# A change to a kernel

A Trainium2 kernel in raw Bass. Each change is traced through the code before it is run; then its result is given, and at the end why.

## The inputs

From the reference program:

~~~python
D_MODEL = 1024
BATCH = 1
SEQ = 256
DEPTH = 2
N_HEADS = 16
N_KV_HEADS = 4
HEAD_DIM = D_MODEL // N_HEADS
KV_GROUP = N_HEADS // N_KV_HEADS
QKV_DIM = (N_HEADS + 2 * N_KV_HEADS) * HEAD_DIM
SCALE = HEAD_DIM ** -0.5
GRID_W = 64
ROPE_THETA = 10000.0
ROPE_AXIS_DIM = HEAD_DIM // 2
Q_BLOCK = 128
WINDOW = 128
N_MIXERS = 2
N_REL_BUCKETS = 32
REL_MAX_DIST = 128
N_GROUPS = 4
EXPERTS_PER_GROUP = 4
N_EXPERTS = N_GROUPS * EXPERTS_PER_GROUP
TOP_K_IN_GROUP = 2
D_EXPERT = D_MODEL // 2
NORM_EPS = 1e-6
NEG_INF = -1e30
kernel_name = 'hybrid_axial_window_gqa_hier_moe_encoder'
_drawn_inputs = setup_inputs
def setup_inputs(seed: int = 0) -> dict:
    key = jax.random.key(seed)
    ks = jax.random.split(key, 16)
    f32 = jnp.float32
    nrm = lambda k, shape, scale: jax.random.normal(k, shape, f32) * scale
    return {
        'x': nrm(ks[0], (BATCH, SEQ, D_MODEL), 1.0),
        'ln_mix': 1.0 + nrm(ks[1], (DEPTH, D_MODEL), 0.02),
        'w_qkv': nrm(ks[2], (DEPTH, D_MODEL, QKV_DIM), D_MODEL ** -0.5),
        'q_norm': 1.0 + nrm(ks[3], (DEPTH, HEAD_DIM), 0.02),
        'k_norm': 1.0 + nrm(ks[4], (DEPTH, HEAD_DIM), 0.02),
        'w_o': nrm(ks[5], (DEPTH, N_HEADS * HEAD_DIM, D_MODEL), (N_HEADS * HEAD_DIM) ** -0.5),
        'rel_bias': nrm(ks[6], (N_HEADS, N_REL_BUCKETS), 0.5),
        'sinks': nrm(ks[7], (DEPTH // N_MIXERS, N_HEADS), 0.5),
        'ln_ffn': 1.0 + nrm(ks[8], (DEPTH, D_MODEL), 0.02),
        'w_group': nrm(ks[9], (DEPTH, D_MODEL, N_GROUPS), D_MODEL ** -0.5),
        'w_expert': nrm(ks[10], (DEPTH, D_MODEL, N_EXPERTS), D_MODEL ** -0.5),
        'w1': nrm(ks[11], (DEPTH, N_EXPERTS, D_MODEL, D_EXPERT), D_MODEL ** -0.5),
        'w3': nrm(ks[12], (DEPTH, N_EXPERTS, D_MODEL, D_EXPERT), D_MODEL ** -0.5),
        'w2': nrm(ks[13], (DEPTH, N_EXPERTS, D_EXPERT, D_MODEL), D_EXPERT ** -0.5),
    }
def setup_inputs(seed=0):
    import zlib
    import numpy as np
    out = dict(_drawn_inputs(seed))
    spreads = {}
    factors = {'ln_mix': 8.0, 'q_norm': 3.485, 'k_norm': 8.0, 'sinks': 8.0}
    for name, (base, spread) in spreads.items():
        noise = np.random.default_rng([zlib.crc32(name.encode()), seed]).standard_normal(out[name].shape)
        drawn = base * np.exp(spread * noise) if base else spread * noise
        out[name] = __import__('jax').numpy.asarray(drawn.astype(out[name].dtype))
    for name, factor in factors.items():
        out[name] = (out[name] * factor).astype(out[name].dtype)
    return out
~~~

## The kernel

This version passes the check below. Parts that the changes do not touch are left out, as marked.

~~~python
from contextlib import ExitStack
import concourse.bass as bass
import numpy as np
from concourse import mybir
F32 = mybir.dt.float32
I32 = mybir.dt.int32
ALU = mybir.AluOpType
ACT = mybir.ActivationFunctionType
AX = mybir.AxisListType.X
P = 128
D = 1024
SEQ = 256
TT = SEQ // P
KB = D // P
DEPTH = 2
# ... lines 16 to 22 left out
GROUPS, PER_GROUP = 4, 4
EXPERTS = GROUPS * PER_GROUP
DE = 512
FB = DE // P
PAIRS = EXPERTS // 2
# ... lines 28 to 31 left out
LOGITS = GROUPS + EXPERTS
REL = 2 * SEQ
STEPS = 2 * TT
SLICES = 2 * STEPS
DUOS = 2 * SLICES
def shape_constants():
    i = np.arange(P)
    ident = np.eye(P, dtype=np.float32)
    before = (i[:, None] < i[None, :]).astype(np.float32)
    slot = np.broadcast_to(np.arange(SLOTS, dtype=np.float32), (P, SLOTS))
    place_no = slot + np.float32(1.0)
    group = np.broadcast_to(np.arange(EXPERTS, dtype=np.float32) // PER_GROUP, (P, EXPERTS))
    half = HD // 4
# ... lines 45 to 49 left out
    table = np.concatenate([ident, ident[:, ::-1], before, slot, place_no, group, rope], 1).astype(np.float32)
# ... lines 51 to 61 left out
def encoder(nc, x, ln_mix, w_qkv, q_norm, k_norm, w_o, rel_bias, sinks, ln_ffn, w_group, w_expert,
            w1, w3, w2, table, spread, out):
    with ExitStack() as ctx:
        def sb(name, shape, dt=F32):
            return ctx.enter_context(nc.sbuf_tensor(name, shape, dt))
        def sem(name):
            return ctx.enter_context(nc.semaphore(name))
        x_sb = sb("x_sb", [P, TT, D])
# ... lines 70 to 74 left out
        ones = sb("ones", [P, P])
        ropet = sb("ropet", [P, 2, 2, TT, HD])
        wr = sb("wr", [P, KB, LOGITS])
        gqk = sb("gqk", [P, DEPTH, 2, HD])
        gains = sb("gains", [P, 2 * DEPTH, KB])
        next_gains = sb("next_gains", [P, DEPTH, KB])
        sink = sb("sink", [P, HEADS])
        stat = sb("stat", [P, 133])
        posm = sb("posm", [P, TT, EXPERTS])
        comb = sb("comb", [P, TT, EXPERTS])
        flag = sb("flag", [P, DEPTH], I32)
        ps = ctx.enter_context(nc.psum_tensor("ps", [P, 8, 512], F32))
# ... lines 87 to 90 left out
        before, o = consts[:, o:o + P], o + P
        slot_no, o = consts[:, o:o + SLOTS], o + SLOTS
        place_no, o = consts[:, o:o + SLOTS], o + SLOTS
        group_no, o = consts[:, o:o + EXPERTS], o + EXPERTS
# ... lines 95 to 99 left out
        def ring_w13(which, kh):
            return w13_view(ring[:, 2 * which + kh, :])
        def ring_w2(kh):
            return w2_view(ring[:, 4 + kh, :])
        wqkv = [attw[:, u, :].rearrange("p (k f) -> p k f", k=KB) for u in range(3)]
        wo = attw[:, 3:5, :].rearrange("p u f -> p (u f)").rearrange("p (b f) -> p b f", b=KB)
        def odd_w13(which, kh):
            return w13_view(attw[:, 2 * which + kh, :])
        def odd_w2(kh):
            return ring_w2(1) if kh else w2_view(attw[:, 4, :])
# ... lines 110 to 115 left out
        prob = attw[:, 1, 2048:4096].rearrange("p (b h k) -> p b h k", b=4, h=2)
# ... lines 117 to 121 left out
        mix_rows = ring[0:DEPTH * KB, 5, 0:128]
        ffn_rows = ring[0:DEPTH * KB, 5, 128:256]
# ... lines 124 to 126 left out
        SMALL = 2 * DEPTH * HD + HEADS
# ... lines 128 to 138 left out
        rt = [work[:, 3584 + 32 * n:3616 + 32 * n] for n in range(14)]
# ... lines 140 to 149 left out
        rc = stat[:, 119:127].rearrange("p (b h) -> p b h", b=4)
# ... lines 151 to 160 left out
        bias_written, out_written = sem("bias_written"), sem("out_written")
# ... lines 162 to 165 left out
                                                             sem("rstd_ready"))
        xt_done, xt_copied = sem("xt_done"), sem("xt_copied")
        qkv_done, sq_done, hms_ready, hms_log, hroot_ready = (sem("qkv_done"), sem("sq_done"), sem("hms_ready"), sem("hms_log"),
                                                              sem("hroot_ready"))
        qkn_ready, turned, turn_copied = sem("qkn_ready"), sem("turned"), sem("turn_copied")
        scored, max_ready, exp_done, rc_ready = sem("scored"), sem("max_ready"), sem("exp_done"), sem("rc_ready")
        p_ready, p1_ready = sem("p_ready"), sem("p1_ready")
# ... lines 173 to 179 stand in the diff
        dve_step, act_step = sem("dve_step"), sem("act_step")
        half_squared, base_ready, tile_log, tile_root, tile_rstd = (sem("half_squared"), sem("base_ready"), sem("tile_log"),
                                                                    sem("tile_root"), sem("tile_rstd"))
        pg0_built, wo_half_used = sem("pg0_built"), sem("wo_half_used")
        ident_landed, rows_landed, small_spread = sem("ident_landed"), sem("rows_landed"), sem("small_spread")
        next_gains_landed = sem("next_gains_landed")
        class MoeSems:
# ... lines 187 to 206 left out
        main = MoeSems("m_", 0)
        extra = [MoeSems(f"x{L}_", 1) for L in range(DEPTH)]
        extra_landed = [sem(f"extra_landed{L}") for L in range(DEPTH)]
        first_banks = (6, 1, 7, 0)
        next_banks = (0, 6, 7, 6)
        def sum_bank(tt, half):
            return (4, 2)[tt] + half
        w1v = w1.rearrange("l (q e) (p h k) f -> l q h e p k f", e=2, h=2, p=P)
        w3v = w3.rearrange("l (q e) (p h k) f -> l q h e p k f", e=2, h=2, p=P)
        w2v = w2.rearrange("l (q e) (p h k) f -> l q h e p k f", e=2, h=2, p=P)
        def duo_place(u):
            step, b = divmod(u, 4)
# ... lines 219 to 225 stand in the diff
            eng.wait_ge(flag_ready, L + 1)
            return eng.value_load(flag[0:1, L:L + 1], min_val=0, max_val=1)
        block = ctx.enter_context(nc.Block())
        @block.sync
        def _(sp):
            def load_wqkv(L, u):
                c = (NQ, 0, 512)[u]
# ... lines 233 to 236 left out
                else:
                    sp.dma_start(wqkv[u], src).then_inc(wq_landed[u - 1], 16)
            def load_wkv(L, kq):
                src = w_qkv[L].rearrange("(k p) f -> p k f", p=P)[:, 2 * kq:2 * kq + 2, NQ:NQ + 512]
                sp.dma_start(wqkv[0][:, 2 * kq:2 * kq + 2, :], src).then_inc(wkv_landed[kq], 16)
            def load_router(L):
                sp.dma_start(wr[:, :, 0:GROUPS], w_group[L].rearrange("(k p) g -> p k g", p=P)).then_inc(wr_landed, 16)
                sp.dma_start(wr[:, :, GROUPS:LOGITS], w_expert[L].rearrange("(k p) g -> p k g", p=P)).then_inc(wr_landed, 16)
            def load_wo(L, a):
                wov = w_o[L].rearrange("(a c j d) f -> c d a j f", a=2, c=2, j=4)
                for c in range(2):
                    sp.dma_start(wo[HD * c:HD * c + HD, 4 * a:4 * a + 4, :], wov[c, :, a]).then_inc(wo_landed, 16)
            def load_unit(L, pair, u, landed, dst=None):
# ... lines 250 to 252 left out
                for e in range(2):
                    sp.dma_start(dst[:, e], view[L, pair, u % 2, e]).then_inc(landed, 16)
# ... lines 255 to 260 left out
            def load_over(L, i):
                n = PAIRS * L + i
                load_pair = load_odd if i % 2 else load_even
                def load_last():
                    sp.wait_ge(main.w2_used, 3 * n + 3)
                    load_unit(L, i + 1, 5, last_landed)
                for u in range(4):
                    if (i == 2 and u == 2) or (i >= 3 and u == 1):
                        load_last()
                    if i + 2 < PAIRS:
                        sp.wait_ge(main.w13_used, 4 * n + u + 1)
                        load_pair(L, i + 2, (u,))
                if i + 2 < PAIRS:
                    sp.wait_ge(main.w2_used, 3 * n + 1)
# ... lines 275 to 278 left out
            sp.dma_start(x_sb[:, 0, :], xv[:, 0, :]).then_inc(x_landed[0], 16)
            for kq in range(4):
                load_wkv(0, kq)
            sp.dma_start(x_sb[:, 1, :], xv[:, 1, :]).then_inc(x_landed[1], 16)
            sp.dma_start(ffn_rows, ln_ffn.rearrange("l (k p) -> (l k) p", p=P)).then_inc(rows_landed, 16)
            sp.dma_start(rel_rows, rel_bias).then_inc(rows_landed, 16)
            sp.dma_start(spread_sb, spread).then_inc(spread_landed, 16)
# ... lines 286 to 290 left out
            sp.wait_ge(bias_written, 16)
            load_unit(0, 0, 5, last_landed)
            for L in range(DEPTH):
                n = PAIRS * (L + 1)
                sp.wait_ge(qkv_done, 6 * (L + 1))
                load_odd(L, 1, (2,))
                load_router(L)
                if L == 0:
                    sp.dma_start(next_gains[:, :, :], ln_ffn.rearrange("l (p k) -> p l k", p=P)).then_inc(next_gains_landed, 16)
                if L:
                    sp.wait_ge(max_ready, DUOS * (L + 1))
                    load_unit(L, 0, 5, last_landed)
                sp.wait_ge(pv_done, SLICES * (L + 1))
                load_odd(L, 1, (0, 1))
                sp.wait_ge(wo_half_used, L + 1)
                load_odd(L, 1, (3,))
                sp.wait_ge(wo_done, 4 * (L + 1))
# ... lines 308 to 310 left out
                if L + 1 < DEPTH:
                    sp.wait_ge(main.w13_used, 4 * n - 3)
                    load_wqkv(L + 1, 0)
                    sp.wait_ge(main.w13_used, 4 * n - 2)
                    load_wqkv(L + 1, 1)
                    sp.wait_ge(main.w13_used, 4 * n - 1)
                    load_wqkv(L + 1, 2)
                    sp.wait_ge(main.w13_used, 4 * n)
                    sp.wait_ge(main.w2_used, 3 * n - 2)
                    for a in range(2):
                        load_wo(L + 1, a)
                with sp.If(more_rounds(sp, L) > 0):
                    with sp.Fori(0, ROUNDS - 1) as r:
                        with sp.Fori(0, PAIRS) as i:
                            sp.wait_ge(extra[L].w2_used, r * (3 * PAIRS) + 3 * i + 1)
                            for u in range(6):
                                load_unit(L, i, u, extra_landed[L])
                    sp.wait_ge(extra[L].scattered, (ROUNDS - 1) * PAIRS)
                if L + 1 < DEPTH:
# ... lines 330 to 343 stand in the diff
            pool.dma_start(bias_dram, bias_rows).then_inc(bias_written, 16)
            def scale_probs(L, u):
                pool.wait_ge(rc_ready, DUOS * L + u + 1)
                for h in range(1 if shared(u) else 2):
                    last = pool.tensor_scalar(prob[:, u % 4, h, :], prob[:, u % 4, h, :], rc[:, u % 4, h:h + 1], None, ALU.mult)
                last.then_inc(p_ready, 1)
            def load_bias(u):
                b = u % 4
                tt, h = duo_place(u)
                if u >= 4:
                    pool.wait_ge(max_ready, DUOS + u - 3)
# ... lines 355 to 357 left out
            for u in range(DUOS):
                scale_probs(0, u)
            pool.wait_ge(bias_written, 16)
            pool.wait_ge(qkv_done, 6 * (DEPTH - 1) + 1)
            for u in range(4):
                load_bias(u)
            for u in range(DUOS):
                if u + 4 < DUOS:
# ... lines 366 to 368 left out
        def _(act):
            act.dma_start(ident, table[:, 0:P]).then_inc(ident_landed, 16)
            act.dma_start(mix_rows, ln_mix.rearrange("l (k p) -> (l k) p", p=P)).then_inc(turn_landed, 16)
            for n, row in enumerate((q_norm, k_norm)):
                act.dma_start(small_rows[:, P * n:P * n + P].rearrange("p (l d) -> p l d", l=DEPTH),
                              row.unsqueeze(0)).then_inc(small_landed, 16)
            act.dma_start(small_rows[:, 2 * P:SMALL], sinks).then_inc(small_landed, 16)
            act.dma_start(consts[:, P:TABLE], table[:, P:TABLE]).then_inc(table_landed, 16)
            def square_x(L):
                for tt in range(TT):
# ... lines 379 to 386 stand in the diff
                                   accum_out=ssq[:, tt:tt + 1]).then_inc(squared, 1)
                act.wait_ge(ms_ready, L + 1)
                act.activation(log, ms, ACT.Ln).then_inc(ms_log, 1)
                act.wait_ge(ms_log, L + 1)
                act.activation(root, log, ACT.Exp, scale=-0.5).then_inc(root_ready, 1)
            def square_tile(L, tt):
                n = TT * L + tt
                for half in range(2):
                    part = x_sb[:, tt, 512 * half:512 * half + 512]
# ... lines 396 to 407 left out
                    act.copy(ps[:, sum_bank(tt, half), :], part).then_inc(seeded, 1)
            def scale_tile(L, tt):
# ... lines 410 to 413 left out
                bank = sum_bank(tt, 0)
                seeds = ps[:, bank:bank + 2, :].rearrange("p h f -> p (h f)").rearrange("p (q k) -> p k q", k=KB)
                act.activation(x_sb[:, tt, :].rearrange("p (k q) -> p k q", k=KB), seeds, ACT.Copy,
                               scale=rstd[:, tt:tt + 1]).then_inc(x_scaled, 1)
            for L in range(DEPTH):
# ... lines 419 to 432 left out
                def copy_k():
                    act.wait_ge(turned, 5 * L + 1)
                    act.copy(kT.rearrange("p a t -> p (a t)"), ps[:, 6, :]).then_inc(turn_copied, 1)
                def copy_q(n):
                    a, tt = divmod(n, 2)
                    act.wait_ge(turned, 5 * L + 2 + n)
                    act.copy(qT[:, a, tt].rearrange("p j q -> p (j q)"),
                             ps[:, (7, 6, 4, 5)[n], :]).then_inc(turn_copied, 1)
                def exps(u):
                    act.wait_ge(max_ready, DUOS * L + u + 1)
                    if u >= 4:
                        act.wait_ge(pt_done, DUOS * L + u - 3)
                    tt, h0 = duo_place(u)
                    for h in range(2):
                        src, scale = ((ps[:, u % 4, 256 * h:256 * h + 256], q_scale[:, tt, h0 + h:h0 + h + 1]) if L == 0 else
                                      (prob[:, u % 4, h, :], 1.0))
                        last = act.activation(prob[:, u % 4, h, :], src, ACT.Exp, bias=nb[:, u % 2, h:h + 1],
# ... lines 450 to 454 left out
                def copy_probs(u):
                    v, c = divmod(u, 2)
                    act.wait_ge(pt_done, DUOS * L + u + 1)
                    if v >= 2:
                        act.wait_ge(pv_done, SLICES * L + v - 1)
                    act.copy(pT[v % 2][:, c],
                             ps[:, 6, :].rearrange("p (t q) -> p t q", t=TT)).then_inc(pt_copied, 1)
                for g in range(4):
                    square_heads(g)
                    if g == 3:
                        copy_k()
                    inverse_head_rms(g)
                    if L == 0 and g == 1:
                        act.wait_ge(bias_made, 1)
                        act.copy(bias_rows, ps[0:HEADS, 3, 0:REL]).then_inc(bias_copied, 1)
                copy_q(0)
                exps(0)
# ... lines 472 to 479 stand in the diff
                for u in range(4, DUOS):
                    if u == 7:
                        copy_q(2)
                    copy_probs(u - 2)
                    if u == 10:
                        copy_q(3)
                    exps(u)
# ... lines 487 to 490 left out
                copy_probs(DUOS - 2)
                copy_probs(DUOS - 1)
# ... lines 493 to 495 left out
                for n in range(2):
                    act.wait_ge(exp_in, 2 * L + n + 1)
                    if n == 0:
                        act.activation(rt[8][:, 0:TT * GROUPS], rt[8][:, 0:TT * GROUPS], ACT.Exp).then_inc(exp_out, 1)
                    else:
                        act.activation(rt[9][:, 0:TT], rt[9][:, 0:TT], ACT.Exp).then_inc(exp_out, 1)
                def moe_pair(m, R, i, last=False):
# ... lines 503 to 506 left out
                    for kh in range(2):
                        act.wait_ge(m.ht_done, 2 * n + kh + 1)
                        act.copy(hT[:, 2 * kh:2 * kh + 2, :].rearrange("p k s -> p (k s)"),
                                 ps[:, 6 + kh, 0:2 * P]).then_inc(m.ht_copied, 1)
                    act.wait_ge(m.pc_turned, n + 1)
                    act.copy(pcT, ps[:, 1, 0:P]).then_inc(m.pct_copied, 1)
                    for half in range(2):
# ... lines 514 to 517 left out
                        for e in range(2):
                            to, of = SLOTS * (2 + e), SLOTS * (2 * e + 1)
                            ins = act.copy(y_sb[to:to + SLOTS, 512 * half:512 * half + 512], ps[of:of + SLOTS, half, :])
                        if last and half == 0:
                            ins.then_inc(m.y1_half, 1)
                    ins.then_inc(m.y1_copied, 1)
                with act.Fori(0, PAIRS - 1) as i:
                    moe_pair(main, L, i)
                moe_pair(main, L, PAIRS - 1, last=True)
                with act.If(more_rounds(act, L) > 0):
                    with act.Fori(0, ROUNDS - 1) as r:
                        with act.Fori(0, PAIRS - 1) as i:
# ... lines 530 to 535 stand in the diff
                    act.wait_ge(main.scattered, PAIRS * (L + 1))
                    act.copy(x_sb[:, 1, 512:D], ps[:, sum_bank(1, 1), :]).then_inc(moe_out_act, 1)
        @block.vector
        def _(dve):
            steps = [0]
            def step(ins):
                steps[0] += 1
                ins.then_inc(dve_step, 1)
                dve.wait_ge(dve_step, steps[0])
            dve.memset(ones[:, :], 1.0)
            dve.memset(rel_t[BUCKETS:BUCKETS + 1, :], NEG).then_inc(consts_set, 1)
            dve.wait_ge(gains_turned, 1)
            dve.tensor_copy(gains[:, 0:DEPTH, :].rearrange("p n k -> p (n k)"), ps[:, 0, 0:DEPTH * KB]).then_inc(gains_ready, 1)
            dve.wait_ge(gains_ready, 1)
            def copy_small():
                dve.wait_ge(small_spread, 1)
                dve.tensor_copy(gqk.rearrange("p l w d -> p w l d"),
                                ps[:, 2, 0:2 * P].rearrange("p (w l d) -> p w l d", w=2, l=DEPTH))
                step(dve.tensor_copy(sink[:, :], ps[:, 2, 2 * P:SMALL]))
            def copy_rows():
                dve.wait_ge(gains_turned, 2)
                dve.tensor_copy(gains[:, DEPTH:2 * DEPTH, :].rearrange("p n k -> p (n k)"), ps[:, 3, 0:DEPTH * KB])
# ... lines 558 to 571 left out
            def mean_square(L):
                dve.wait_ge(squared, TT * (L + 1))
                dve.tensor_scalar(ms, ssq, 1.0 / D, EPS, ALU.mult, ALU.add).then_inc(ms_ready, 1)
            def inverse_rms(L):
# ... lines 576 to 578 left out
                dve.scalar_tensor_tensor(rstd, near, 1.5, root, ALU.add, ALU.mult).then_inc(rstd_ready, 1)
                dve.wait_ge(rstd_ready, L + 1)
            def start_mean_square(L, tt):
                n = TT * L + tt
                dve.wait_ge(half_squared, 2 * n + 1)
                dve.tensor_scalar(base[:, tt:tt + 1], first_sum[:, tt:tt + 1], 1.0 / D, EPS, ALU.mult, ALU.add).then_inc(base_ready, 1)
            def tile_inverse_rms(L, tt):
# ... lines 586 to 589 left out
                dve.scalar_tensor_tensor(at(ms), at(second_sum), 1.0 / D, at(base), ALU.mult, ALU.add)
# ... lines 591 to 593 left out
                dve.scalar_tensor_tensor(at(rstd), at(near), 1.5, at(root), ALU.add, ALU.mult).then_inc(tile_rstd, 1)
                dve.wait_ge(tile_rstd, n + 1)
            def copy_xt(L, tt):
                for kh in range(2):
                    dve.wait_ge(xt_done, 8 * L + 2 * tt + kh + 1)
                    g = gains[:, L, 4 * kh:4 * kh + 4].unsqueeze(2).broadcast_to([P, 4, P])
                    dve.tensor_tensor(xT[:, 4 * kh:4 * kh + 4, P * tt:P * tt + P],
                                      ps[:, 4 + 2 * tt + kh, :].rearrange("p (k q) -> p k q", k=4), g,
                                      ALU.mult).then_inc(xt_copied, 1)
            def copy_xr(L, tt, kh):
                dve.wait_ge(xt_done, 8 * L + 4 + 2 * tt + kh + 1)
                g = gains[:, L + DEPTH, 4 * kh:4 * kh + 4].unsqueeze(2).broadcast_to([P, 4, P])
                dve.tensor_tensor(xr[tt][:, 4 * kh:4 * kh + 4, :],
                                  ps[:, 6 * tt + kh, :].rearrange("p (k q) -> p k q", k=4), g, ALU.mult).then_inc(xt_copied, 1)
            def head_norm(L, g, only=None):
# ... lines 609 to 621 left out
                def mean_squares():
                    dve.wait_ge(sq_done, 6 * L + g + 1)
                    step(dve.tensor_reduce(hs[:, 0:nh], sq[:, 0:w].rearrange("p (h d) -> p h d", h=nh), AX, ALU.add))
                    dve.tensor_scalar(hm[:, 0:nh], hs[:, 0:nh], ms_r2[:, tt:tt + 1], EPS, ALU.mult, ALU.add).then_inc(hms_ready, 1)
# ... lines 626 to 636 left out
                def add_rotated():
                    if part and slot >= 2:
                        dve.wait_ge(turned, 5 * L + slot)
                    dve.tensor_tensor(dst, shaped(t1), shaped(t2), ALU.add).then_inc(qkn_ready, 1)
                def inverse_norms():
# ... lines 642 to 644 left out
                    step(dve.scalar_tensor_tensor(hn[:, 0:nh], hn[:, 0:nh], 1.5, hr[:, 0:nh], ALU.add, ALU.mult))
# ... lines 646 to 662 left out
                for n, do in enumerate(parts):
# ... lines 664 to 676 left out
            def duo_max(L, u):
                bank = ps[:, u % 4, :].rearrange("p (h k) -> p h k", h=2)
                dve.wait_ge(scored, DUOS * L + u + 1)
                if L == 0:
                    step(dve.tensor_reduce(mx[:, u % 2, :], bank, AX, ALU.max))
# ... lines 682 to 688 left out
                if u >= 4:
                    dve.wait_ge(pt_done, DUOS * L + u - 3)
                for h in range(2):
                    ins = dve.tensor_tensor_reduce(prob[:, b, h, :], bank[:, h, :], bias_sb[b][:, h, :], SCALE,
                                                   sink[:, h0 + h:h0 + h + 1], ALU.add, ALU.max, mx[:, u % 2, h:h + 1])
                step(ins)
                dve.tensor_scalar(nb[:, u % 2, :], mx[:, u % 2, :], -1.0, None, ALU.mult).then_inc(max_ready, 1)
            def invert_sum(L, u):
                dve.wait_ge(exp_done, DUOS * L + u + 1)
                total = sm[:, u % 2, :]
                if L == 1:
                    step(dve.tensor_tensor(rs[:, u % 2, :], total, se[:, u % 2, :], ALU.add))
                    total = rs[:, u % 2, :]
# ... lines 702 to 711 stand in the diff
                if s == 0:
                    dve.wait_ge(qkv_done, 6 * (L + 1))
                dve.tensor_copy(oT[:, 4 * a:4 * a + 4, P * tt:P * tt + P],
# ... lines 715 to 722 stand in the diff
            at_e = top_at[:, 8 * TT:16 * TT].rearrange("p (t w) -> p t w", t=TT)
# ... lines 724 to 737 stand in the diff
                dve.wait_ge(sel_ready, TT * L + tt + 1)
            def place(L, tt):
                dve.wait_ge(pos_done, TT * L + tt + 1)
                step(dve.scalar_tensor_tensor(posm[:, tt, :], ps[:, 0, 64 + E * tt:64 + E * tt + E], 1.0, sel[:, tt, :], ALU.add, ALU.mult))
                places = place_no.unsqueeze(1).broadcast_to([P, PER_GROUP, SLOTS])
# ... lines 743 to 748 stand in the diff
            def weigh_choice_in(L):
                dve.tensor_tensor(eg, lg8[:, :, 0:GROUPS], top_g[:, :, 0:1].broadcast_to([P, TT, GROUPS]), ALU.subtract)
                dve.tensor_tensor(e12.unsqueeze(2), top_e[:, :, 1:2], top_e[:, :, 0:1], ALU.subtract)
                step(dve.tensor_tensor(oh2, sel, oh1, ALU.subtract))
                step(dve.tensor_tensor(eg, eg, rstd.unsqueeze(2).broadcast_to([P, TT, GROUPS]), ALU.mult))
                dve.tensor_tensor(e12, e12, rstd, ALU.mult).then_inc(exp_in, 2)
                dve.wait_ge(exp_in, 2 * L + 2)
            def weigh_choice(L):
                dve.wait_ge(exp_out, 2 * L + 2)
                dve.tensor_scalar(second_w, e12, 1.0, None, ALU.add)
                step(dve.tensor_reduce(sum_g, eg, AX, ALU.add))
# ... lines 760 to 762 left out
                dve.tensor_tensor(oh1, oh1, first_w.unsqueeze(2).broadcast_to([P, TT, E]), ALU.mult)
                step(dve.tensor_tensor(oh2, oh2, second_w.unsqueeze(2).broadcast_to([P, TT, E]), ALU.mult))
                step(dve.tensor_tensor(comb[:, :, :], oh1[:, :, :], oh2[:, :, :], ALU.add))
            def experts(t, n, count):
                return t[:, :, n:n + count] if isinstance(n, int) else t[:, :, bass.ds(n, count)]
            def spread_over(t, n, count):
                return experts(t, n, count).unsqueeze(3).broadcast_to([P, TT, count, SLOTS])
# ... lines 770 to 776 left out
            def copy_gathered(L, m, G, q, bank):
                dve.wait_ge(m.gathered, QUARTERS * G + q + 1)
                g = next_gains[:, L, 2 * q:2 * q + 2].unsqueeze(2).broadcast_to([P, 2, 2 * P])
                dve.tensor_tensor(xg[:, 2 * q:2 * q + 2, :], ps[:, bank, :].rearrange("p (k c) -> p k c", k=2), g,
                                  ALU.mult).then_inc(m.xg_copied, 1)
            def moe_pair(L, m, R, i, group, j, first=False, last=False):
                n = PAIRS * R + i
                G = GROUPS * R + group
                if not first:
                    dve.wait_ge(m.pc_turned, n)
                dve.wait_ge(m.pg_built, (GROUPS + m.credit) * R + group + m.credit + 1)
# ... lines 788 to 794 left out
                for kh in range(2):
                    part = slice(2 * kh, 2 * kh + 2)
                    dve.tensor_tensor(h[:, part], h[:, part], ps[:, 7, :].rearrange("p (q k) -> p k q", k=FB)[:, part],
                                      ALU.mult).then_inc(m.h_ready, 1)
                if j and not last:
                    for q in range(QUARTERS):
                        copy_gathered(L, m, G + 1, q, next_banks[q])
# ... lines 802 to 812 left out
            def first_group(L, m, R):
                dve.wait_ge(next_gains_landed, 16)
                for q, bank in enumerate(first_banks):
                    copy_gathered(L, m, GROUPS * R, q, bank)
            def moe_round(L, m, R, first):
                moe_pair(L, m, R, 0, 0, 0, first=first)
                with dve.Fori(0, GROUPS - 1) as g:
                    moe_pair(L, m, R, 2 * g + 1, g, 1)
                    moe_pair(L, m, R, 2 * g + 2, g + 1, 0)
                moe_pair(L, m, R, PAIRS - 1, GROUPS - 1, 1, last=True)
            for L in range(DEPTH):
# ... lines 824 to 833 left out
                if L == 0:
                    make_rotary_tables()
                    copy_rows()
                else:
                    step(dve.tensor_tensor(gqk[:, L, 1, :], gqk[:, L, 1, :], gqk[:, L, 0, :], ALU.mult))
                for g in range(4):
                    head_norm(L, g)
# ... lines 841 to 854 stand in the diff
                duo_max(L, 10)
                duo_max(L, 11)
                invert_sum(L, 10)
                head_norm(L, 5, 3)
                for u in range(11, DUOS - 1):
                    duo_max(L, u + 1)
                    invert_sum(L, u)
                    if u == 11 or u == 14:
                        copy_o(L, 1 if u == 11 else 2)
                invert_sum(L, DUOS - 1)
                def add_attention(n):
                    tt, half = divmod(n, 2)
                    dve.wait_ge(wo_done, 4 * L + n + 1)
                    xs = x_sb[:, tt, 512 * half:512 * half + 512]
                    dve.tensor_tensor(xs, xs, ps[:, sum_bank(tt, half), :], ALU.add).then_inc(attn_added, 1)
# ... lines 870 to 872 left out
                dve.memset(lg8, NEG)
# ... lines 874 to 877 left out
                choose(L, 0)
                add_attention(2)
                place(L, 0)
                start_mean_square(L, 1)
                copy_xr(L, 1, 0)
                add_attention(3)
                copy_xr(L, 1, 1)
                tile_inverse_rms(L, 1)
                choose(L, 1)
                place(L, 1)
                see_overflow(L)
                first_group(L, main, L)
                weigh_choice_in(L)
                weigh_choice(L)
                moe_round(L, main, L, L == 0)
                with dve.If(more_rounds(dve, L) > 0):
                    m = extra[L]
                    dve.wait_ge(main.scattered, PAIRS * (L + 1))
                    with dve.Fori(0, ROUNDS - 1) as r:
                        dve.tensor_scalar(posm[:, :, :], posm[:, :, :], -float(SLOTS), None, ALU.add).then_inc(m.pg_built, 1)
                        dve.wait_ge(m.pg_built, (GROUPS + 1) * r + 1)
                        build_gather(m, 0)
                        first_group(L, m, r)
                        moe_round(L, m, r, True)
# ... lines 902 to 909 stand in the diff
        @block.tensor
        def _(pe):
            def turn_x(L, tt, khs=range(2)):
                if L == 0:
# ... lines 914 to 920 stand in the diff
                    last.then_inc(xt_done, 1)
            def turn_added(L, tt, kh):
                pe.wait_ge(attn_added, 4 * L + 2 * tt + kh + 1)
                for k in range(4):
                    c = (4 * kh + k) * P
                    last = pe.transpose(ps[:, 6 * tt + kh, P * k:P * k + P], x_sb[:, tt, c:c + P], ident)
                last.then_inc(xt_done, 1)
            def stay_awake(count, place=None):
# ... lines 929 to 935 stand in the diff
            pe.wait_ge(turn_landed, 16)
            pe.transpose(ps[:, 0, 0:ng], mix_rows, ident[0:ng, 0:ng]).then_inc(gains_turned, 1)
            turn_x(0, 0, [1])
            stay_awake(2)
            def spread_small():
                pe.wait_ge(consts_set, 1)
                pe.wait_ge(small_landed, 48)
                pe.matmul(ps[:, 2, 0:SMALL], ones[0:1, :], small_rows, start=True, stop=True).then_inc(small_spread, 1)
# ... lines 944 to 953 left out
            for L in range(DEPTH):
# ... lines 955 to 988 left out
                def scores(v):
# ... lines 990 to 993 left out
                    else:
                        pe.wait_ge(exp_done if L == 0 else max_ready, DUOS * L + 2 * v - 2)
# ... lines 996 to 1005 left out
                def turn_probs(u):
                    if shared(u):
                        pe.wait_ge(p1_ready, shared_before(L, u + 1))
                    else:
                        pe.wait_ge(p_ready, DUOS * L + u + 1)
                    if u:
                        pe.wait_ge(pt_copied, DUOS * L + u)
                    else:
                        pe.wait_ge(turn_copied, 5 * L + 3)
                    for h in (1, 0):
                        if shared(u) and h == 0:
                            pe.wait_ge(p_ready, DUOS * L + u + 1)
                        for t in range(TT):
                            q0 = 256 * t + P * h
                            last = pe.transpose(ps[:, 6, q0:q0 + P], prob[:, u % 4, h, P * t:P * t + P], order)
                    last.then_inc(pt_done, 1)
                def weigh(v):
                    s, jj = divmod(v, 2)
                    a = s // 2
                    pe.wait_ge(pt_copied, DUOS * L + 2 * v + 2)
# ... lines 1026 to 1034 left out
                def project(n, bs):
                    tt, half = divmod(n, 2)
                    if bs[0] == 0:
# ... lines 1038 to 1041 left out
                        else:
                            pe.wait_ge(exp_done if L == 0 else max_ready, DUOS * (L + 1))
# ... lines 1044 to 1106 left out
                def logits(tt, ks):
                    for k in ks:
                        if k % 4 == 0:
                            pe.wait_ge(xt_copied, 8 * L + 5 + 2 * tt + k // 4)
                        last = pe.matmul(ps[:, 0, LOGITS * tt:LOGITS * tt + LOGITS], xr[tt][:, k, :], wr[:, k, :],
                                         start=(k == 0), stop=(k == KB - 1))
                    if ks[-1] == KB - 1:
                        last.then_inc(logits_done, 1)
# ... lines 1115 to 1123 stand in the diff
                turn_added(L, 0, 0)
                turn_added(L, 0, 1)
                project(2, range(2, 4))
                project(3, range(0, 4))
                pe.wait_ge(wr_landed, 32 * (L + 1))
                logits(0, range(KB))
                project(2, range(4, 8))
# ... lines 1131 to 1136 left out
                def gather(m, q, bank, tiles=range(TT)):
                    room = ps[:, bank, :].rearrange("p (k e t s) -> p k e t s", k=2, e=PER_GROUP, t=TT)
                    for k in range(2):
                        c = (2 * q + k) * P
                        for tt in tiles:
                            last = pe.matmul(room[:, k, :, tt, :], x_sb[:, tt, c:c + P],
# ... lines 1143 to 1145 left out
                def scatter(m, n, final=False):
                    for half in range(2):
# ... lines 1148 to 1153 left out
                        for tt in range(TT):
                            rows = slice(2 * SLOTS * tt, 2 * SLOTS * tt + 2 * SLOTS)
                            last = pe.matmul(ps[:, sum_bank(tt, half), :], pcT[rows, :], y_sb[rows, 512 * half:512 * half + 512],
# ... lines 1157 to 1159 left out
                            elif final and half == 0:
                                last.then_inc(half_summed, 1)
                    last.then_inc(m.scattered, 1)
                def moe_pair(m, R, i, group, j, built, landed, w13=ring_w13, w2=ring_w2, first=False, last_pair=False):
                    n = PAIRS * R + i
                    G = GROUPS * R + group
# ... lines 1166 to 1200 left out
                    def down(kh, half):
                        for k in range(2 * kh, 2 * kh + 2):
                            for e in range(2):
                                last = pe.matmul(ps[64 * e:64 * e + 64, half, :],
                                                 hT[:, k, 64 * e:64 * e + 64],
                                                 w2(kh)[:, e, k % 2, 512 * half:512 * half + 512],
# ... lines 1207 to 1225 left out
                def first_group(m, L):
                    for q, bank in enumerate(first_banks):
                        if q == QUARTERS - 1:
                            pe.wait_ge(flag_ready, L + 1)
                        gather(m, q, bank)
                def moe_round(m, R, built, even_has, odd_has, odd_w13, odd_w2):
                    moe_pair(m, R, 0, 0, 0, built, even_has(0, 0), first=True)
                    with pe.Fori(0, GROUPS - 1) as g:
                        moe_pair(m, R, 2 * g + 1, g, 1, g + built, odd_has(2 * g + 1, g), odd_w13, odd_w2)
                        moe_pair(m, R, 2 * g + 2, g + 1, 0, g + built + 1, even_has(2 * g + 2, g + 1))
                    moe_pair(m, R, PAIRS - 1, GROUPS - 1, 1, built + GROUPS - 1, odd_has(PAIRS - 1, GROUPS - 1), odd_w13, odd_w2,
# ... lines 1237 to 1239 left out
                for q in range(2):
                    gather(main, q, first_banks[q], [0])
                logits(1, range(4, 8))
                gather(main, 2, first_banks[2], [0])
                unused = ps[:, first_banks[2], :].rearrange("p (k e t s) -> p k e t s", k=2, e=PER_GROUP, t=TT)[:, 0, :, 1, :]
                stay_awake(7, unused)
                rank(1)
                stay_awake(3, unused)
                pe.wait_ge(main.pg_built, GROUPS * L + 1)
                pe.wait_ge(x_scaled, TT * (L + 1))
                for q in range(3):
                    gather(main, q, first_banks[q], [1])
                pe.wait_ge(flag_ready, L + 1)
                gather(main, 3, first_banks[3])
                pe.wait_ge(seeded, 2 * TT * (L + 1))
                b0 = PAIRS * L
                def even_has(i, half_i):
                    return lambda u: pe.wait_ge(*((even_landed[u], 32 * half_i + 32 * (PAIRS // 2 * L + 1)) if u < 5 else
                                                  (last_landed, 32 * i + 32 * (b0 + 1))))
                def odd_has(i, half_i):
                    return lambda u: pe.wait_ge(*((odd_landed[u], 32 * half_i + 32 * (PAIRS // 2 * L + 1)) if u < 5 else
                                                  (last_landed, 32 * i + 32 * (b0 + 1))))
                moe_round(main, L, GROUPS * L + 1, even_has, odd_has, odd_w13, odd_w2)
                scatter(main, PAIRS * (L + 1), final=True)
# ... lines 1264 to 1266 left out
            def rounds_of(L):
                m = extra[L]
                pe.transpose(ps[:, 7, 0:P], ident, ident).then_inc(m.w2_used, 1)
                with pe.Fori(0, ROUNDS - 1) as r:
                    has = lambda i, half_i: (lambda u: pe.wait_ge(extra_landed[L], 192 * PAIRS * r + 192 * i + 192))
                    built = (GROUPS + 1) * r + 2
                    pe.wait_ge(m.pg_built, built)
                    first_group(m, L)
# ... lines 1275 to 1277 left out
            for L in range(DEPTH):
# ... lines 1279 to 1297 left out
~~~

## The check

Each version is built for the chip and then run in the instruction-level simulator with its race detector on. The run must end, and the outputs must be finite and agree with the reference within bounds. A version can fail by a data race, a semaphore race, a deadlock, NaN or inf, wrong values, a read of memory that it has not written, or a refusal by the build. The simulator fills memory that was never written with NaN and refuses most reads of bytes that still belong to an earlier tile.

## Change 1, to the kernel above

~~~diff
--- before.py
+++ after.py
@@ -173,7 +173,7 @@
         pt_done, pt_copied, pv_done, o_copied = sem("pt_done"), sem("pt_copied"), sem("pv_done"), sem("o_copied")
         wo_done, attn_added = sem("wo_done"), sem("attn_added")
         logits_done, exp_in, exp_out, sel_ready = sem("logits_done"), sem("exp_in"), sem("exp_out"), sem("sel_ready")
-        pos_done, routed, flag_ready = sem("pos_done"), sem("routed"), sem("flag_ready")
+        pos_done, counts_done, routed, flag_ready = sem("pos_done"), sem("counts_done"), sem("routed"), sem("flag_ready")
         tile_summed, half_summed = sem("tile_summed"), sem("half_summed")
         seeded, x_scaled = sem("seeded"), sem("x_scaled")
         moe_out_dve, moe_out_act = sem("moe_out_dve"), sem("moe_out_act")
@@ -219,7 +219,7 @@
             a, tt = divmod(step, 2)
             return tt, 8 * a + 4 * (b % 2) + 2 * (b // 2)
         def shared(u):
-            return u < 4 or u == 8 or u >= 10
+            return u < 4 or u >= 8
         def shared_before(L, u):
             return sum(shared(n) for n in range(DUOS)) * L + sum(shared(n) for n in range(u))
         def more_rounds(eng, L):
@@ -330,14 +330,12 @@
                     load_even(L + 1, 0, range(3))
                     sp.wait_ge(bias_landed[3], 16)
                     load_even(L + 1, 0, range(3, 5))
-            for n, (tt, half) in enumerate(((0, 0), (1, 0), (0, 1), (1, 1))):
-                if n == 2:
-                    sp.wait_ge(moe_out_act, 2 * DEPTH - 1)
-                else:
-                    sp.wait_ge(moe_out_dve, 2 * DEPTH - 1 + (0, 1, 1, 2)[n])
-                sp.dma_start(out[0, P * tt:P * tt + P, 512 * half:512 * half + 512],
-                             x_sb[:, tt, 512 * half:512 * half + 512]).then_inc(out_written, 16)
-            sp.wait_ge(out_written, 16 * 2 * TT)
+            for half in range(2):
+                sp.wait_ge(moe_out_dve, DEPTH + half)
+                sp.wait_ge(moe_out_act, 3 * DEPTH - 2 + half)
+                cols = slice(512 * half, 512 * half + 512)
+                sp.dma_start(out.rearrange("b (t p) d -> p (b t) d", p=P)[:, :, cols], x_sb[:, :, cols]).then_inc(out_written, 16)
+            sp.wait_ge(out_written, 16 * 2)
         @block.gpsimd
         def _(pool):
             pool.wait_ge(bias_copied, 1)
@@ -379,8 +377,8 @@
                     if L == 0:
                         act.wait_ge(x_landed[tt], 16)
                     else:
-                        act.wait_ge(moe_out_dve, 2 * L)
-                        act.wait_ge(moe_out_act, 2 * L)
+                        act.wait_ge(moe_out_dve, L)
+                        act.wait_ge(moe_out_act, 3 * L)
                     if tt:
                         act.wait_ge(squared, TT * L + tt)
                     act.activation(square_dump, x_sb[:, tt, :], ACT.Square,
@@ -472,8 +470,8 @@
                 copy_q(1)
                 exps(1)
                 exps(2)
+                copy_probs(0)
                 square_heads(4)
-                copy_probs(0)
                 exps(3)
                 copy_probs(1)
                 inverse_head_rms(4)
@@ -530,6 +528,8 @@
                             moe_pair(extra[L], r, i)
                         moe_pair(extra[L], r, PAIRS - 1, last=True)
                     act.wait_ge(extra[L].scattered, (ROUNDS - 1) * PAIRS)
+                act.wait_ge(half_summed, L + 1)
+                act.copy(x_sb[:, 1, 0:512], ps[:, sum_bank(1, 0), :]).then_inc(moe_out_act, 1)
                 act.wait_ge(tile_summed, 2 * L + 2)
                 act.copy(x_sb[:, 0, 512:D], ps[:, sum_bank(0, 1), :]).then_inc(moe_out_act, 1)
                 if L + 1 < DEPTH:
@@ -702,10 +702,12 @@
                 if u >= 4:
                     dve.wait_ge(p_ready, DUOS * L + u - 3)
                 dve.reciprocal(rc[:, u % 4, :], total).then_inc(rc_ready, 1)
-                if shared(u):
-                    dve.wait_ge(rc_ready, DUOS * L + u + 1)
-                    dve.tensor_scalar(prob[:, u % 4, 1, :], prob[:, u % 4, 1, :], rc[:, u % 4, 1:2], None,
-                                      ALU.mult).then_inc(p1_ready, 1)
+                if shared(u) and u != 9:
+                    scale_second(L, u)
+            def scale_second(L, u):
+                dve.wait_ge(rc_ready, DUOS * L + u + 1)
+                dve.tensor_scalar(prob[:, u % 4, 1, :], prob[:, u % 4, 1, :], rc[:, u % 4, 1:2], None,
+                                  ALU.mult).then_inc(p1_ready, 1)
             def copy_o(L, s):
                 a, tt = divmod(s, 2)
                 dve.wait_ge(pv_done, SLICES * L + 2 * s + 2)
@@ -715,8 +717,7 @@
                                 ps[:, 7, :].rearrange("p (j q) -> p j q", j=4)).then_inc(o_copied, 1)
             E = EXPERTS
             by_tile = lambda n, w: rt[n][:, 0:TT * w].rearrange("p (t w) -> p t w", t=TT)
-            lg8, top_g, le, off, lm, top_e = (by_tile(0, 8), by_tile(1, 8), by_tile(2, E), by_tile(3, E), by_tile(4, E),
-                                              by_tile(5, 8))
+            lg8, top_g, off, lm, top_e = by_tile(0, 8), by_tile(1, 8), by_tile(3, E), by_tile(4, E), by_tile(5, 8)
             oh1, sel, eg, e12 = by_tile(6, E), by_tile(7, E), by_tile(8, GROUPS), rt[9][:, 0:TT]
             oh2, sum_g, first_w, second_w, oh_sum = by_tile(10, E), rt[11][:, 0:TT], rt[12][:, 0:TT], rt[12][:, 8:8 + TT], rt[13][:, 0:E]
             at_g = top_at[:, 0:8 * TT].rearrange("p (t w) -> p t w", t=TT)
@@ -724,14 +725,13 @@
             def choose(L, tt):
                 logit = ps[:, 0, LOGITS * tt:LOGITS * tt + LOGITS]
                 dve.wait_ge(logits_done, TT * L + tt + 1)
-                dve.tensor_copy(lg8[:, tt, 0:GROUPS], logit[:, 0:GROUPS])
-                step(dve.tensor_copy(le[:, tt, :], logit[:, GROUPS:LOGITS]))
+                step(dve.tensor_copy(lg8[:, tt, 0:GROUPS], logit[:, 0:GROUPS]))
                 for vals, top, at in ((lg8, top_g, at_g), (lm, top_e, at_e)):
                     step(dve.max(top[:, tt, :], vals[:, tt, :]))
                     step(dve.max_index(at[:, tt, :], top[:, tt, :], vals[:, tt, :]))
                     if vals is lg8:
                         step(dve.tensor_scalar(off[:, tt, :], group_no, at[:, tt, 0:1], NEG, ALU.not_equal, ALU.mult))
-                        step(dve.tensor_tensor(lm[:, tt, :], le[:, tt, :], off[:, tt, :], ALU.add))
+                        step(dve.tensor_tensor(lm[:, tt, :], logit[:, GROUPS:LOGITS], off[:, tt, :], ALU.add))
                 step(dve.tensor_scalar(oh1[:, tt, :], slot_no[:, 0:E], at_e[:, tt, 0:1], None, ALU.is_equal))
                 dve.scalar_tensor_tensor(sel[:, tt, :], slot_no[:, 0:E], at_e[:, tt, 1:2], oh1[:, tt, :],
                                          ALU.is_equal, ALU.add).then_inc(sel_ready, 1)
@@ -743,6 +743,7 @@
                 dve.tensor_tensor(pg[:, tt], places, posm[:, tt, 0:PER_GROUP].unsqueeze(2).broadcast_to([P, PER_GROUP, SLOTS]),
                                   ALU.is_equal).then_inc(main.pg_built if tt else pg0_built, 1)
             def see_overflow(L):
+                dve.wait_ge(counts_done, TT * (L + 1))
                 step(dve.tensor_reduce(sum_g[:, 0:1], ps[:, 0, 64 + TT * E:64 + 2 * TT * E], AX, ALU.max))
                 dve.tensor_scalar(flag[:, L:L + 1], sum_g[:, 0:1], float(SLOTS), None, ALU.is_gt).then_inc(flag_ready, 1)
                 dve.wait_ge(flag_ready, L + 1)
@@ -841,14 +842,16 @@
                 for v in range(5):
                     duo_max(L, 2 * v)
                     duo_max(L, 2 * v + 1)
+                    invert_sum(L, 2 * v)
                     if v in (1, 4):
                         head_norm(L, 4 + v // 4, 0)
-                    invert_sum(L, 2 * v)
                     if v in (2, 4):
                         head_norm(L, 3 + v // 2, 1)
                     invert_sum(L, 2 * v + 1)
                     if v in (2, 4):
                         head_norm(L, 3 + v // 2, 2)
+                    if v == 4:
+                        scale_second(L, 9)
                     if v == 3:
                         copy_o(L, 0)
                         head_norm(L, 4, 3)
@@ -902,8 +905,6 @@
                         dve.wait_ge(m.scattered, PAIRS * r + PAIRS)
                 dve.wait_ge(tile_summed, 2 * L + 1)
                 dve.tensor_copy(x_sb[:, 0, 0:512], ps[:, sum_bank(0, 0), :]).then_inc(moe_out_dve, 1)
-                dve.wait_ge(half_summed, L + 1)
-                dve.tensor_copy(x_sb[:, 1, 0:512], ps[:, sum_bank(1, 0), :]).then_inc(moe_out_dve, 1)
                 if L + 1 == DEPTH:
                     dve.wait_ge(main.scattered, PAIRS * (L + 1))
                     dve.tensor_copy(x_sb[:, 1, 512:D], ps[:, sum_bank(1, 1), :]).then_inc(moe_out_dve, 1)
@@ -914,7 +915,10 @@
                     pe.wait_ge(x_landed[tt], 16)
                 for kh in khs:
                     if L:
-                        pe.wait_ge(moe_out_act if kh else moe_out_dve, 2 * L - 1 + tt)
+                        if tt == kh == 0:
+                            pe.wait_ge(moe_out_dve, L)
+                        else:
+                            pe.wait_ge(moe_out_act, 3 * L - 2 + (kh if tt == 0 else 2 * kh))
                     for k in range(4):
                         c = (4 * kh + k) * P
                         last = pe.transpose(ps[:, 4 + 2 * tt + kh, P * k:P * k + P], x_sb[:, tt, c:c + P], ident)
@@ -929,7 +933,7 @@
                 for _ in range(count):
                     pe.matmul(ps[:, 7, 0:P] if place is None else place, ones[:, :], ones[:, :], start=True, stop=True)
             pe.wait_ge(consts_set, 1)
-            stay_awake(8)
+            stay_awake(9)
             pe.wait_ge(ident_landed, 16)
             ng = DEPTH * KB
             turn_x(0, 0, [0])
@@ -1115,9 +1119,9 @@
                 def rank(tt):
                     pe.wait_ge(sel_ready, TT * L + tt + 1)
                     row = rt[7][:, EXPERTS * tt:EXPERTS * tt + EXPERTS]
-                    for o, counted in ((64, before), (64 + TT * EXPERTS, ones[:, :])):
-                        last = pe.matmul(ps[:, 0, o + EXPERTS * tt:o + EXPERTS * tt + EXPERTS], counted, row, start=True, stop=True)
-                    last.then_inc(pos_done, 1)
+                    for o, counted, done in ((64, before, pos_done), (64 + TT * EXPERTS, ones[:, :], counts_done)):
+                        pe.matmul(ps[:, 0, o + EXPERTS * tt:o + EXPERTS * tt + EXPERTS], counted, row,
+                                  start=True, stop=True).then_inc(done, 1)
                 project(1, range(4, 8))
                 weigh(SLICES - 1)
                 project(2, range(0, 2))
~~~

### Trace

1. The hunks in order.
- H1: adds the semaphore `counts_done`.
- H2: `shared(u)` now includes u = 9; touches `p_ready`, `p1_ready`, `prob`.
- H3: output stores become two DMAs by column half, with new waits on `moe_out_dve` and `moe_out_act`.
- H4: `square_x` waits become `L` and `3 * L`.
- H5: ScalarE `copy_probs(0)` moves ahead of `square_heads(4)`; bank 6, `pT`.
- H6: ScalarE gains the copy of bank `sum_bank(1, 0)` = 2 into `x_sb[:, 1, 0:512]`.
- H7: `scale_second` is split out of `invert_sum`.
- H8, H9: `le` is removed; `lm` is built from `logit` in PSUM bank 0.
- H10: `see_overflow` waits on `counts_done`.
- H11: `invert_sum(L, 2 * v)` moves ahead of `head_norm`; `scale_second(L, 9)` is added.
- H12: VectorE loses the bank 2 copy and its `half_summed` wait.
- H13: `turn_x` waits are recounted.
- H14: `stay_awake(9)`, bank 7.
- H15: `rank` increments `pos_done` on the first matmul and `counts_done` on the second; bank 0.

2. H15 and H10, the accesses to bank 0. With E = 16 and TT = 2, `rank(0)` writes bank 0 columns 64..79 (`before`) and then 96..111 (`ones`). `rank(1)` writes 80..95 and then 112..127. Both matmuls write all 128 partitions. In the old code one increment, `last.then_inc(pos_done, 1)`, sat on the second matmul. Now `pos_done` fires when the first matmul completes.

`place(L, tt)` runs `dve.wait_ge(pos_done, TT * L + tt + 1)` and at once reads `ps[:, 0, 64 + E * tt:64 + E * tt + E]`. For L = 0, tt = 0 the wait is `pos_done` >= 1 and the read is columns 64..79. The data read is complete, since its own matmul raised the semaphore.

3. Is that read ordered with the second matmul, which writes columns 96..111 of the same bank? TensorE has no wait between the two matmuls of `rank`, so the second is free to run as soon as the first has gone. VectorE waits on `counts_done` only in `see_overflow`, which comes after `place(L, 0)`, `choose(L, 1)` and `place(L, 1)`. In `place`, the read is the instruction directly after the `pos_done` wait, with nothing between. The instructions before it, `choose(L, 0)` and `add_attention(2)`, wait on `logits_done`, `sel_ready` and `wo_done`.

The call `rank(0)` lies in lines left out, so its position against the increment that meets the `wo_done` wait of `add_attention(2)` is not printed. For tt = 1 everything is printed: VectorE runs `choose(L, 1)`, whose last wait is `sel_ready` >= 2; TensorE's `rank(1)` starts on that same value; `place(L, 1)` follows directly and waits only for `pos_done` >= 2. It reads columns 80..95 while the matmul into 112..127 is unordered with it.

The Trainium skill, "PSUM — Partial Sum Buffer", states that two engines on the same bank and quadrant at once raise `PSUM_COLLISION`, that a different address in the same bank and quadrant still collides, and that the guard must go by bank. Both accesses span all four quadrants of bank 0. Finding: an unordered TensorE write and VectorE read of one bank, at the latest in `place(0, 1)`.

4. H10 on its own terms. `counts_done` reaches 2 after `rank(1)` of layer 0 and 4 in layer 1; the wait `TT * (L + 1)` gives 2 and 4. The reduce over columns 96..127 therefore follows both count matmuls. The second matmul's `start=True` clears bits, not data, so columns 64..95 keep their values.

5. H8 and H9. `tensor_tensor(lm, logit[:, GROUPS:LOGITS], off, add)` has one PSUM input and one SBUF input, which is legal for VectorE. The bank 0 read now happens later, but still before the `sel_ready` increment on which `rank(tt)` waits, and `step` completes it first. `logit` is written under `logits_done`, waited at the top of `choose`. `logits(1, range(0, 4))` is in lines left out; it needs `xt_copied` >= 8L + 7, raised by `copy_xr(L, 1, 0)` after `choose(L, 0)`. That keeps those writes behind the later read.

6. H6, H12, H4, H13: the counts. ScalarE in layer 0 increments `moe_out_act` three times: value 1 for tile 1 half 0, value 2 for tile 0 half 1, value 3 for tile 1 half 1. In layer 1 it gives 4 (tile 1 half 0) and 5 (tile 0 half 1). VectorE gives 1 in layer 0, then 2 (tile 0 half 0) and 3 (tile 1 half 1) in layer 1.

`square_x(1)` waits for 1 and 3, which is all four parts. `turn_x(1, ...)`: (tt 0, kh 0) waits `moe_out_dve` >= 1; (0, 1) waits 3 - 2 + 1 = 2; (1, 0) waits 1; (1, 1) waits 3. Each value names the copy of the part transposed. The `half_summed` wait moved along with the copy. ScalarE reads bank 2 while the remaining scatter matmuls of half 1 write banks 5 and 3, and VectorE reads bank 4, so the banks differ.

7. H3. Half 0 waits `moe_out_dve` >= 2 and `moe_out_act` >= 4, the writers of columns 0..511 of both tiles. Half 1 waits 3 and 5, the writers of columns 512..1023. Both access patterns are [128, 2, 512] with partitions in dim 0. Two DMAs of 16 give the final wait of 32.

8. H2, H7, H11. DUOS = 16. Shared duos are 0..3 and 8..15, twelve per layer. VectorE's `p1_ready` increments come in the order u = 0, 1, 2, 3, 8, then 9 from `scale_second(L, 9)` at v = 4, then 10 onward. `turn_probs(9)` waits `shared_before(0, 10)` = 6, the sixth increment, which is u = 9; `turn_probs(10)` waits 7. GpSimd scales only h = 0 for u = 9, so head 1 is scaled once. `rc[:, 1, 1]` is rewritten by `invert_sum(L, 13)`, later on VectorE and after several `step` waits.

Can the delay deadlock? Between `invert_sum(L, 9)` and `scale_second(L, 9)` stands `head_norm(L, 5, 2)`; its body is partly left out, and no printed wait there depends on `pt_done` of duo 9. Moving `invert_sum(L, 2)` ahead of `head_norm(L, 4, 0)` needs `exp_done` >= 3, from `exps(2)`, which precedes `square_heads(4)` on ScalarE. At v = 4, `exps(8)` needs `max_ready` >= 9, already raised by `duo_max(L, 8)`.

9. H5. `copy_probs(0)` waits `pt_done` >= 1, which needs `p1_ready` >= 1 and `p_ready` >= 1, both following `invert_sum(L, 0)` at v = 0, and `turn_copied` >= 3 from `copy_q(1)`. None depends on `square_heads(4)`. H14 adds one more matmul into bank 7 before any reader of it; H1 adds one semaphore.

10. Weighing. The recounted waits of steps 6 to 9 agree with their increments, and no deadlock or wrong value follows from the printed lines. The one fault found is structural: after H15 no semaphore orders the count matmul of `rank` with the bank 0 read in `place`, and this holds on every schedule, in layer 0 already. The forecast is a failure by a PSUM bank conflict between that TensorE write and that VectorE read, reported as a data race.

Verdict before the run: it fails with a data race (chance of passing: 12 in 100).

### Result

The version failed with a data race.

~~~text
PsumBankConflict: PSUM bank conflict (core 0): DVE READ(ps) and the earlier PE WRITE(ps) both use PSUM bank 0, partitions 0-31, and nothing orders them: the earlier instruction is PE instruction #274 and engine DVE is only synchronized with PE instructions through #273.
Prior Instruction I-3412 :  PE Matmult out=[dt.float32@ps_set+96:[[4096, 128], [1, 16]]] in=[dt.float32@work_set+3808:[[4096, 128], [1, 16]], dt.float32@ones_set:[[128, 128], [1, 128]]] start_tensor_calc=True stop_tensor_calc=True tile_size=(128, 128) tile_position=(0, 0)  update:S[counts_done]++1
Current Instruction I-1747 : DVE TensorScalarPtr wait:S[pos_done]>=1 out=[dt.float32@posm_set:[[32, 128], [1, 16]]] in=[dt.float32@ps_set+64:[[4096, 128], [1, 16]], 1, dt.float32@work_set+3808:[[4096, 128], [1, 16]]] op0=AluOpType.add reverse0=False op1=AluOpType.mult reverse1=False apply_transpose=False is_tensor_scalar_addr=False is_scalar_tensor_tensor=True is_tensor_tensor_scan=False negate_second_output=False  update:S[dve_step]++1
  Fil
~~~

## Trying a fix

Step 3. The prior PE instruction, #274, is the `ones` matmul of `rank(0)` at column 96, raising `counts_done`. The DVE read at column 64 in `place(0, 0)` waits `pos_done` >= 1, covering only #273. Issuing the count matmul first puts both under `pos_done`, for both tiles.

~~~diff
--- before.py
+++ after.py
@@ -1120,5 +1120,5 @@
                     pe.wait_ge(sel_ready, TT * L + tt + 1)
                     row = rt[7][:, EXPERTS * tt:EXPERTS * tt + EXPERTS]
-                    for o, counted, done in ((64, before, pos_done), (64 + TT * EXPERTS, ones[:, :], counts_done)):
+                    for o, counted, done in ((64 + TT * EXPERTS, ones[:, :], counts_done), (64, before, pos_done)):
                         pe.matmul(ps[:, 0, o + EXPERTS * tt:o + EXPERTS * tt + EXPERTS], counted, row,
                                   start=True, stop=True).then_inc(done, 1)
~~~

TensorE matmuls complete in order, so `pos_done` on the second one now covers both bank 0 writes before `place` reads. Columns are disjoint, and `start=True` clears bits, not data. Each semaphore still gains one per tile, so the counts in `place` and `see_overflow` hold, and no new wait can deadlock. The main risk is a second fault, hidden so far, in the moved `prob` scaling or output copies, whose surroundings are partly left out. Chance of passing: 87 in 100.

The patched version passed the check.

The pass confirms that ordering `place` behind both matmuls of `rank` removes the conflict, with counts and waits that run to the end; the version was not run on a chip. The patch cures the fault for both tiles. It gives up the early `pos_done` of the change and leaves the `counts_done` wait in `see_overflow` redundant. Holding the `ones` matmul until the read in `place` has completed is another place to mend. The other hunks were not tested singly.

## Why change 1 failed

The rule comes from the Trainium skill, "PSUM — Partial Sum Buffer": two engines must be ordered per bank and quadrant, even on disjoint columns. Before the change, `last.then_inc(pos_done, 1)` on the second matmul protected the read in `place`.

A chip is exposed too: by that page, an overlap in time raises `PSUM_COLLISION` and can give the reader wrong data, here `posm`. How often the two overlap on a chip: not run.

The trace in hindsight. Step 3 decided it, and it holds. It left tt = 0 open because the call `rank(0)` is not printed; the message settles that the waits before `place(0, 0)`, the `wo_done` wait of `add_attention(2)` among them, do not cover the `ones` matmul, so the conflict is met there, before the `place(0, 1)` that the trace proved. Steps 5, 6 and 8 leaned on left-out lines (`logits(1, range(0, 4))`, the increments in `scatter`, the body of `head_norm`). The patched version keeps those parts of the change and passes, which clears them together and in the simulator only.

To carry over. When a semaphore increment moves from the last matmul of a run to an earlier one, check that the remaining matmuls do not write the PSUM bank and quadrant that the released engine reads or writes. Disjoint columns do not separate them; a wait on the last such matmul, or holding the remaining ones until that access has completed, does.
